# A change to a kernel

A Trainium2 kernel in raw Bass. Each change is traced through the code before it is run; then its result is given, and at the end why.

## The inputs

From the reference program:

~~~python
D_MODEL = 2048
BATCH = 1
SEQ = 256
DEPTH = 1
S5_WIDTH = D_MODEL // 2
S5_GROUP = 16
S5_GROUPS = S5_WIDTH // S5_GROUP
S5_STATE = 64
S5_DT_MIN = 0.001
S5_DT_MAX = 0.1
DN_HEADS = 8
DN_DK = 128
DN_DV = 128
DN_QK_WIDTH = DN_HEADS * DN_DK
DN_V_WIDTH = DN_HEADS * DN_DV
DN_CONV = 4
DN_CHUNK = 64
DN_DT_MIN = 0.001
DN_DT_MAX = 0.1
FFN_DIM = 5632
FFN_CONV = 3
NORM_EPS = 1e-6
OFF_U = S5_WIDTH
OFF_QKV = OFF_U + 2 * DN_QK_WIDTH + DN_V_WIDTH
OFF_Z = OFF_QKV + DN_V_WIDTH
OFF_BETA = OFF_Z + DN_HEADS
OFF_ALPHA = OFF_BETA + DN_HEADS
OFF_GS = OFF_ALPHA + D_MODEL
N_IN = OFF_GS + D_MODEL
SPLITS = [OFF_U, OFF_QKV, OFF_Z, OFF_BETA, OFF_ALPHA, OFF_GS]
GRID_W = 64
CTX_LEN = 256
D_MIX = D_MODEL
D_ATTN = D_MIX // 2
D_RWKV = D_MIX - D_ATTN
HEAD_DIM = 64
N_HEADS_A = D_ATTN // HEAD_DIM
N_KV_HEADS = 4
GQA_GROUP = N_HEADS_A // N_KV_HEADS
WINDOW = 128
BLOCK = 128
BAND = BLOCK + 2 * WINDOW
ROPE_BASE = 10000.0
RWKV_HEAD = 64
N_HEADS_R = D_RWKV // RWKV_HEAD
def setup_inputs(seed=0):
    out = dict(first_inputs(seed))
    for name, value in second_inputs(seed + 1).items():
        if name != "x":
            out[name + "_2"] = value
    return out
def setup_inputs(seed=0):
    import zlib
    import numpy as np
    out = dict(_drawn_inputs(seed))
    spreads = {}
    factors = {'mix_norm_w': 4.271,
     's5_log_dt': 38.352,
     's5_a_re': 64.0,
     's5_a_im': 38.128,
     's5_b_re': 52.584,
     's5_b_im': 54.912,
     's5_c_re': 53.32,
     's5_c_im': 53.736,
     'dn_norm_w': 8.0,
     'ffn_norm_w': 3.855,
     'final_norm_w': 2.742,
     'ada_b_2': 2.781,
     'norm1_g_2': 5.249,
     'norm2_g_2': 26.113,
     'attn_sink_2': 8.0,
     'w_up_2': 13.557,
     'k_k_2': 200.0,
     'k_a_2': 5.173,
     'lnx_g_2': 172.43,
     'lnx_b_2': 200.0,
     'w0_2': 3.664}
    for name, (base, spread) in spreads.items():
        noise = np.random.default_rng([zlib.crc32(name.encode()), seed]).standard_normal(out[name].shape)
        drawn = base * np.exp(spread * noise) if base else spread * noise
        out[name] = jnp.asarray(drawn.astype(out[name].dtype))
    for name, factor in factors.items():
        out[name] = (out[name] * factor).astype(out[name].dtype)
    return out
~~~

## The kernel

This version passes the check below. Parts that the changes do not touch are left out, as marked.

~~~python
import concourse.bass as bass
from concourse import mybir
from contextlib import ExitStack, contextmanager
import numpy as np
F32 = mybir.dt.float32
F32R = mybir.dt.float32r
U32 = mybir.dt.uint32
ALU = mybir.AluOpType
ACT = mybir.ActivationFunctionType
AX = mybir.AxisListType
ds = bass.ds
P = 128
# ... lines 13 to 30 left out
class Steps:
    def __init__(self, sem, names):
        self.sem, self.names, self.k = sem, names, 0
    def did(self, name):
        assert self.names[self.k % len(self.names)] == name, (self.names[self.k % len(self.names)], name)
        self.k += 1
        return self.sem
    def at(self, i, name):
        return self.sem, i * len(self.names) + (self.names.index(name) + 1)
    def before(self, i, bodies=1):
        return self.sem, i * (bodies * len(self.names))
# ... lines 42 to 60 left out
COL, _c0 = {}, 0
for _n, _c in PARAMS:
    COL[_n] = _c0
    _c0 += _c
NPAR = _c0
def program(nc, d):
    ctx = ExitStack()
    with ctx:
        base = (nc.sbuf_base + 63) // 64 * 64
        def sb(name, shape, offset, dt=F32):
            return nc.alloc_sbuf_tensor_at(name, [P] + list(shape), dt, offset=base + int(offset * KB))
        def sem(name):
            return ctx.enter_context(nc.semaphore(name))
        def steps(name, names):
            return Steps(sem(name), names.split())
# ... lines 76 to 79 left out
        par = sb("par", [NPAR], 80)
# ... lines 81 to 91 left out
        H0, A0, TMP = 87.75, 119.75, 191.75
# ... lines 93 to 95 left out
        def pcol(name, n=0, width=1):
            return par[:, COL[name] + n:COL[name] + n + width]
# ... lines 98 to 158 left out
        pa = [ctx.enter_context(nc.psum_tensor(f"pa{n}", [P, 512], F32)) for n in range(4)]
# ... lines 160 to 230 left out
        def norm_act(act, n, x=x):
            for q in range(4):
                act.activation(hf[:, 4 * q:4 * q + 4, :], x[:, 4 * q:4 * q + 4, :], ACT.Square)\
                   .then_inc(na.did(f"sq{q}"), 1)
            act.wait_ge(*nv.at(n, "var"))
            act.activation(rstd[:], var[:], ACT.Sqrt).then_inc(na.did("sqrt"), 1)
        def norm_pe(pe, n):
            for q in range(4):
                pe.wait_ge(*na.at(n, f"sq{q}"))
                for t in range(4 * q, 4 * q + 4):
                    mm = pe.matmul(pa[0][:, 0:T], ones[:], hf[:, t, :], start=t == 0, stop=t == KD - 1)
            mm.then_inc(np_.did("sum"), 1)
        def norm_dve(dve, n, w, out, x=x):
            dve.wait_ge(*np_.at(n, "sum"))
            dve.tensor_scalar(var[:], pa[0][:, 0:T], 1.0 / D, EPS, ALU.mult, ALU.add)\
               .then_inc(nv.did("var"), 1)
            dve.wait_ge(*na.at(n, "sqrt"))
            dve.reciprocal(rstd[:], rstd[:]).then_inc(nv.did("rec"), 1)
            dve.wait_ge(*nv.at(n, "rec"))
# ... lines 250 to 279 left out
        def settle(eng):
            eng.sem_inc(settled, 1)
# ... lines 282 to 314 left out
        mrg_v, mrg_a, mrg_lo = steps("mrg_v", "sum"), sem("mrg_hi"), sem("mrg_lo")
# ... lines 316 to 369 left out
        def s5_coef_act(act):
            act.activation(s_w[:, 0, :], pcol("log_dt", 0, 32), ACT.Exp).then_inc(s5ca.did("dt"), 1)
# ... lines 372 to 375 left out
            act.activation(s_w[:, 7, :], s_w[:, 3, :], ACT.Sin, scale=0.5).then_inc(s5ca.did("half"), 1)
# ... lines 377 to 408 left out
        def s5_pool(pool):
            with pool.Fori(0, 8) as i:
                pool.wait_ge(*s5p.before(i))
                settle(pool)
                pool.dma_start(s_bt[:], d["s5_b"][ds(i, 1)].rearrange("a p r n -> p (a r) n")).then_inc(s5_in, 16)
                pool.wait_ge(*s5v.before(i))
                settle(pool)
                pool.dma_start(s_ct[:], d["s5_c"][ds(i, 1)].rearrange("a p q r n -> p (a q) r n")).then_inc(s5_ct_in, 16)
        def s5_act(act):
            with act.Fori(0, 8) as i:
                act.wait_ge(*s5v.before(i))
                act.wait_ge(*s5p.before(i))
                settle(act)
                act.activation(s_u[:], u[:, ds(i, 1), :], ACT.Copy).then_inc(s5a.did("u"), 1)
                for q in range(4):
                    b = q % 2
                    act.wait_ge(*s5v.at(i, f"f2_{q}"))
                    act.wait_ge(*(s5v.at(i, f"x1_{q - 2}") if q >= 2 else s5v.before(i)))
# ... lines 427 to 430 left out
                    act.wait_ge(*(s5a.at(i, f"cos_{q - 1}") if q else s5a.before(i)))
                    act.activation(s_hs[:], s_fr[:, b, :], ACT.Sin, scale=PI_IN).then_inc(s5a.did(f"hs_{q}"), 1)
# ... lines 433 to 443 left out
        def s5_dve(dve):
            def turns(i, q):
                th = s_w[:, 5, ds(i * 4 + q, 1)]
                dve.wait_ge(*(s5v.at(i, f"f2_{q - 1}") if q else s5v.before(i)))
# ... lines 448 to 451 left out
                dve.wait_ge(*(s5a.at(i, f"hs_{q - 2}") if q >= 2 else s5a.before(i)))
                dve.scalar_tensor_tensor(s_fr[:, q % 2, :], s_io[:], th, s_rd[:], ALU.mult, ALU.subtract)\
                   .then_inc(s5v.did(f"f2_{q}"), 1)
            with dve.Fori(0, 8) as i:
                turns(i, 0)
                dve.wait_ge(s5_ct_in, i * 16 + 16)
                for q in range(4):
# ... lines 459 to 466 left out
                    dve.wait_ge(*s5p.before(i))
# ... lines 468 to 489 left out
                    dve.wait_ge(*(s5p.at(i, f"y_{q - 2}") if q >= 2 else s5p.before(i)))
# ... lines 491 to 496 left out
                dve.wait_ge(*s5a.before(i))
                dve.scalar_tensor_tensor(s_y[:], s_u[:], par[:, ds(i + COL["s5_d"], 1)], pa[2][:, 0:T],
                                         ALU.mult, ALU.add).then_inc(s5v.did("y"), 1)
        def s5_pe(pe):
            def readout(i, q):
                pe.wait_ge(*s5v.at(i, f"x2_{q}"))
                if q == 0:
                    pe.wait_ge(*s5v.before(i))
# ... lines 505 to 507 left out
            with pe.Fori(0, 8) as i:
                pe.wait_ge(*s5a.at(i, "u"))
                pe.wait_ge(s5_in, i * 16 + 16)
                for q in range(4):
                    r = slice(32 * q, 32 * q + 32)
                    pe.wait_ge(*(s5v.at(i, f"v1_{q - 2}") if q >= 2 else s5v.before(i)))
# ... lines 514 to 524 left out
        def unit_act(act, n, base_t):
            with act.Fori(0, 4) as i:
                act.wait_ge(*l2v.before(i + 4 * n))
                settle(act)
                act.activation(d_sq[:], qkv[:, ds(i * 2 + base_t, 2), :], ACT.Square).then_inc(l2a.did("sq"), 1)
                act.wait_ge(*l2v.at(i + 4 * n, "eps"))
                act.activation(d_rn[:], d_rn[:], ACT.Sqrt).then_inc(l2a.did("sqrt"), 1)
                if n == 0:
                    ada_act(act, i + 16, 0)
        def unit_pe(pe, n):
            with pe.Fori(0, 4) as i:
                pe.wait_ge(*l2a.at(i + 4 * n, "sq"))
                pe.wait_ge(*l2v.before(i + 4 * n))
                pe.matmul(pa[0][:], ones[:], d_sq[:], start=True, stop=True).then_inc(l2p.did("sum"), 1)
# ... lines 539 to 542 left out
        def unit_dve(dve, n, base_t, scale):
            with dve.Fori(0, 4) as i:
                j = i + 4 * n
                dve.wait_ge(*l2p.at(j, "sum"))
                dve.tensor_scalar(d_rn[:], pa[0][:].rearrange("p (a t) -> p a t", a=2), EPS, scale,
                                  ALU.add, ALU.mult).then_inc(l2v.did("eps"), 1)
                dve.wait_ge(*l2a.at(j, "sqrt"))
                dve.reciprocal(d_rn[:], d_rn[:]).then_inc(l2v.did("rec"), 1)
                dve.wait_ge(*l2v.at(j, "rec"))
# ... lines 552 to 554 left out
        def rows_act(act):
# ... lines 556 to 560 left out
            act.activation(d_el[H8, 0, 0:1], pcol("a_log")[H8], ACT.Exp).then_inc(rwa.did("ea"), 1)
# ... lines 562 to 649 left out
        def dn_act(act):
            with act.Fori(0, 4) as i:
                act.wait_ge(*dnv.before(i))
# ... lines 653 to 658 left out
                act.wait_ge(*dnp.at(i, "vt"))
                settle(act)
                for a in range(2):
                    for t in range(2):
                        m = a * 2 + t
                        last = act.activation(d_bv[:, m, :], pa[3][:, m * P:m * P + P], ACT.Copy,
                                              scale=d_cols[:, t, 1, ds(i * 2 + a, 1)])
# ... lines 666 to 672 left out
                act.activation(d_qg[:], pa[2][:].rearrange("p (a t) -> p a t", a=2), ACT.Square)\
                   .then_inc(dna.did("sq"), 1)
                act.wait_ge(*dnv.at(i, "var"))
                act.activation(d_kg[:], d_kg[:], ACT.Sqrt).then_inc(dna.did("sqrt"), 1)
                ada_act(act, i + ADA_DN, 1)
        def dn_dve(dve):
            def b2(n):
                return pa[n][:].rearrange("p (a t) -> p a t", a=2)
            with dve.Fori(0, 4) as i:
                dve.wait_ge(*dnv.before(i))
# ... lines 683 to 710 left out
                dve.wait_ge(*dnp.at(i, "kk"))
                dve.tensor_tensor(i_a[:], b4(0), i_a[:], ALU.mult).then_inc(dnv.did("at"), 1)
                dve.tensor_tensor(d_at[:], d_e1[:], bc4(masks[:, 7:8, :]), ALU.mult).then_inc(dnv.did("aqm"), 1)
                dve.wait_ge(*dnv.at(i, "aqm"))
                dve.wait_ge(*dnp.at(i, "kq"))
                dve.tensor_tensor(d_at[:], b4(2), d_at[:], ALU.mult).then_inc(dnv.did("aq"), 1)
                dve.memset(d_s[:], 0.0).then_inc(dnv.did("init"), 1)
                dve.wait_ge(*dnv.at(i, "init"))
# ... lines 719 to 732 left out
                dve.wait_ge(*dnp.at(i, "sum"))
                dve.tensor_scalar(d_kg[:], b2(0), 1.0 / P, EPS, ALU.mult, ALU.add).then_inc(dnv.did("var"), 1)
                dve.wait_ge(*dna.at(i, "sqrt"))
                dve.reciprocal(d_kg[:], d_kg[:]).then_inc(dnv.did("rec"), 1)
                dve.wait_ge(*dnv.at(i, "rec"))
                dve.scalar_tensor_tensor(d_kb[:], b2(2), pcol("dn_norm"), d_kg[:], ALU.mult, ALU.mult)\
# ... lines 739 to 742 left out
        def dn_pe(pe):
# ... lines 744 to 748 left out
            with pe.Fori(0, 4) as i:
# ... lines 750 to 757 left out
                each(lambda a, t, m, s: pe.matmul(pa[0][:, m], d_k[:, a, s], d_kb[:, a, s], start=True, stop=True), "kk")
                pe.wait_ge(*dna.at(i, "q"))
                each(lambda a, t, m, s: pe.matmul(pa[2][:, m], d_k[:, a, s], d_q[:, a, s], start=True, stop=True), "kq")
                pe.wait_ge(*dnv.at(i, "kd"))
                each(lambda a, t, m, s: pe.transpose(pa[3][:, m], d_v[:, a, s], ident[:]), "vt")
                pe.wait_ge(*dnv.at(i, "init"))
                settle(pe)
# ... lines 765 to 768 left out
                for c in range(NCH):
# ... lines 770 to 777 left out
                    settle(pe)
# ... lines 779 to 790 left out
                    ada_chunk_dn(pe, i, c)
                pe.wait_ge(*dna.at(i, "sq"))
                pe.matmul(pa[0][:], ones[:], d_qg[:], start=True, stop=True).then_inc(dnp.did("sum"), 1)
                ada_columns(pe, i + ADA_DN)
        xc = sb("xc", [KD, T], A0 + 32)
        hc_hi = sb("hc_hi", [KD, T], A0, F32R)
        hc_lo = sb("hc_lo", [KD, T], A0 + 16, F32R)
        T2 = 2 * T
        zk = sb("zk", [8, T2], A0 + 32)
        zv = sb("zv", [8, T2], A0 + 48)
        zl = sb("zl", [2, T2], A0 + 64)
        kv = sb("kv", [4, T2], A0 + 68)
        zg = sb("zg", [2, T], A0 + 76)
        zr = sb("zr", [8, T], A0)
        q = sb("q", [8, T], A0 + 8)
        ts0 = sb("ts0", [28], A0 + 78)
        t_cos = sb("t_cos", [T], H0)
        t_sin = sb("t_sin", [T], H0 + 1)
# ... lines 809 to 811 left out
        t_s = sb("t_s", [4, T2], H0 + 4.5)
        t_v = sb("t_v", [4, T], H0 + 12.5)
        t_band = sb("t_band", [2, T2], H0 + 16.5)
# ... lines 815 to 819 left out
        k_s, k_a = pair("k_s", [T2], H0, 2), pair("k_a", [T2], H0 + 4, 2)
        k_kd = sb("k_kd", [T2], H0 + 8)
        k_cs = sb("k_cs", [T2], H0 + 10)
        k_gi = sb("k_gi", [T2], H0 + 12)
        k_gp = sb("k_gp", [T2], H0 + 14)
        j_a, j_t = pair("j_a", [4, P], H0, 2), pair("j_t", [4, P], H0 + 4, 2)
        j_tt, j_p = pair("j_tt", [4, P], H0 + 8, 2), pair("j_p", [4, P], H0 + 12, 2)
        k_kk = sb("k_kk", [T2], H0 + 16)
        k_vt = sb("k_vt", [4, P], H0 + 18)
        k_g, k_bh, k_kh = (pair(n, [T2], H0 + o, 2) for n, o in (("k_g", 20), ("k_bh", 24), ("k_kh", 28)))
        R2, R3, R4, RAW = A0 + 16, A0 + 68, A0 + 78.25, 32
        k_ah = pair("k_ah", [T2], R2, 2)
# ... lines 832 to 836 left out
        k_x = sb("k_x", [T], R2 + 13)
        k_bo = sb("k_bo", [T], R2 + 14)
        k_ln = sb("k_ln", [T], R2 + 15)
        k_masks = sb("k_masks", [10, P], R3)
        k_bd = sb("k_bd", [P], R3 + 5)
# ... lines 842 to 847 stand in the diff
        o_lo = sb("o_lo", [KD, T], H0 + 16, F32R)
        def order(e):
            return range(NCH) if e == 0 else range(NCH - 1, -1, -1)
        xc_in = sem("xc_in")
        mix_set = sem("mix_set")
        att_in, rwk_in = sem("att_in"), sem("rwk_in")
        k_up_in, k_gate_in = sem("k_up_in"), sem("k_gate_in")
        rop = steps("rope_pe", "rot")
        rov = steps("rope_dve", "sin cos add")
        vtp, vta = sem("att_v_pe"), sem("att_v_act")
        ata = steps("att_act", "q p0 p1 p2 p3 e t0 t1 t2 t3 o")
        atv = steps("att_dve", "s0 s1 s2 s3 m0 m1 m2 m3 c n d den r g0 g1 g2 g3")
        atp = steps("att_pe", "s0 s1 s2 s3 t0 t1 t2 t3 o")
        low_a = sem("low_act")
# ... lines 862 to 887 stand in the diff
        def mix_scales(dve, link, row, scale, g):
            link(dve.scalar_tensor_tensor(nscale[:, row, :], scale, 1.0, pcol(g, 0, KD), ALU.add, ALU.mult))
        def project2(pe):
            def piece(rnd, k, o, half, wide, turn):
                tiles = [(s, half * 8 + s) for s in range(8)]
# ... lines 893 to 897 left out
                for n, (s, t) in enumerate(tiles):
                    hi, lo = (w[:, k % 4, s * P:s * P + P] for w in (w_hi, w_lo))
                    for w, ctx_in, lat_in, last in ((lo, hc_hi, h_hi, False), (hi, hc_lo, h_lo, False),
# ... lines 901 to 905 left out
                        mm = pe.matmul(po[o % 4][:, T:T2], w, lat_in[:, t, :], start=False, stop=end,
# ... lines 907 to 916 left out
        def shifted(dve, out, src, n, wide, at, inc):
# ... lines 918 to 925 left out
            dve.scalar_tensor_tensor(out[P0 + a], src[P0 + b], par[:, ds_of(COL["ts_prev"], n)], out[P0 + a],
                                     ALU.mult, ALU.add).then_inc(shift_sum, 1)
            dve.wait_ge(shift_sum, at + 2)
            dve.scalar_tensor_tensor(out[P0 + b], src[P0 + a], par[:, ds_of(COL["ts_next"], n)], out[P0 + b],
# ... lines 930 to 933 left out
        def rope_pe(pe, n0, tile, count):
            for j in range(count):
                pe.wait_ge(*rov.before(n0 + j))
# ... lines 937 to 958 left out
        def att_pe(pe, g):
            with pe.Fori(0, 4) as i:
                b = i + 4 * g
                pe.wait_ge(*ata.at(b, "q"))
                pe.wait_ge(*atv.before(b))
# ... lines 964 to 982 left out
        def att_act(act, g):
            with act.Fori(0, 4) as i:
                b = i + 4 * g
                act.wait_ge(*ata.before(b))
# ... lines 987 to 1000 left out
        def att_dve(dve, g):
            with dve.Fori(0, 4) as i:
# ... lines 1003 to 1005 left out
                dve.wait_ge(*ata.before(b))
# ... lines 1007 to 1020 left out
                dve.reciprocal(st[2], st[2]).then_inc(atv.did("r"), 1)
# ... lines 1022 to 1025 left out
        def ffn_up_act(act, phase, f, round_act):
            def body(i, rnd, k):
# ... lines 1028 to 1035 left out
                if k % 4 == 3:
                    act.wait_ge(ff_prod, j + (KF * f + 1))
                    settle(act)
                    act.activation(f_hi[:, ds(j, 1), :], conv_v[:], ACT.Copy).then_inc(ff_hi, 1)
            round_act(act, phase, 22, body)
        def ffn_up_dve(dve, phase, f, round_dve, conv):
            def body(i, rnd, k):
                o, j = k // 2, i * 2 + k // 4
                w = lambda n: par[:, ds(i * 4 + (COL["ffn_conv"] + 88 * n + o), 1)]
# ... lines 1045 to 1097 left out
        def rk_pool(pool):
# ... lines 1099 to 1103 left out
            with pool.Fori(1, 8) as j:
                pool.wait_ge(*rkp.at(j - 1, "a1"))
                settle(pool)
                load(j, 0, k_up_in)
                pool.wait_ge(*rkp.before(j))
                settle(pool)
                load(j, 2, k_gate_in)
        def rk_act(act):
            with act.Fori(0, 8) as j:
# ... lines 1113 to 1120 stand in the diff
                    then(act.activation(k_s[e][:], bank[e][0][:], ACT.Sigmoid, bias=par[:, ds(j + (COL["w0"] + 8 * e), 1)]),
                         f"s{e}")
                    act.wait_ge(*rkp.at(j, f"a{e}"))
                    settle(act)
                    then(act.activation(k_a[e][:], bank[e][1][:], ACT.Sigmoid, bias=par[:, ds(j + (COL["a0"] + 8 * e), 1)]),
                         f"a{e}")
                act.wait_ge(*rkp.at(j, "vt"))
                then(act.activation(k_vt[:], b4(3), ACT.Copy), "vt")
                for e in range(2):
                    act.wait_ge(*rkv.at(j, f"sm{e}"))
                    then(act.activation(k_g[e][:], k_cs[:], ACT.Exp, scale=-DECAY), f"g{e}")
                    then(act.activation(k_gi[:], k_cs[:], ACT.Exp, scale=DECAY), f"gi{e}")
                    then(act.activation(k_gp[:], k_gp[:], ACT.Exp, scale=-DECAY), f"gp{e}")
                    act.wait_ge(*rkp.at(j, f"bt{e}"))
                    then(act.activation(k_bt[e][:], quarters(bank[e][2]), ACT.Copy), f"bt{e}")
                    act.wait_ge(*rkp.at(j, f"kt{e}"))
                    then(act.activation(k_kt[e][:], quarters(bank[e][3]), ACT.Copy), f"kt{e}")
                for x in "cl":
                    for e in range(2):
                        act.wait_ge(*rkp.at(j, f"nv{e}{x}"))
                        act.activation(k_nv[e][:], bank[e][1][:, 0:T].rearrange("p (n c) -> p n c", n=2), ACT.Copy)\
                           .then_inc(rka.did(f"nv{e}{x}"), 1)
                    for s in range(NCH):
                        for e in range(2):
                            c = order(e)[s]
# ... lines 1146 to 1157 stand in the diff
                    ins.then_inc(rkv.did(name), 1)
                    dve.wait_ge(*rkv.at(j, name))
                def signal(ins, name):
                    ins.then_inc(rkv.did(name), 1)
                def scale(name, e=0):
                    return par[:, ds(j + (COL[name] + 8 * e), 1)]
                def tile(v, lat=False):
# ... lines 1165 to 1178 stand in the diff
                        dve.wait_ge(*rka.at(j, "gi0"))
                    s, b = (k_s[e][:], k_cs[:]) if e == 0 else (k_s[e][:, ::-1], k_cs[:, ::-1])
                    then(dve.tensor_tensor_scan(b, k_rst[:], s, 0.0, ALU.mult, ALU.add), f"cs{e}")
                    signal(dve.tensor_tensor(k_gp[:], k_cs[:], k_s[e][:], ALU.subtract), f"sm{e}")
                    dve.wait_ge(*rka.at(j, f"a{e}"))
                    then(dve.tensor_scalar(k_kd[:], k_a[e][:], 1.0, scale("k_a"), ALU.subtract, ALU.mult), f"t{e}")
                    then(dve.scalar_tensor_tensor(k_kd[:], k_kd[:], 1.0, tile(zk), ALU.add, ALU.mult), f"kd{e}")
                    then(dve.tensor_tensor(k_bh[e][:], k_kk[:], k_a[e][:], ALU.mult), f"b0{e}")
                    dve.wait_ge(*rka.at(j, f"gp{e}"))
                    signal(dve.tensor_tensor(k_bh[e][:], k_bh[e][:], k_gi[:], ALU.mult), f"b1{e}")
                    signal(dve.tensor_tensor(k_kh[e][:], k_kd[:], k_gi[:], ALU.mult), f"kh{e}")
                    signal(dve.tensor_tensor(k_ah[e][:], k_kk[:], k_gp[:], ALU.mult), f"ah{e}")
                    bo = k_bo if e == 0 else k_x
                    then(dve.scalar_tensor_tensor(bo[:], k_kd[:, T:T2], scale("r_k"), tile(zr), ALU.mult, ALU.mult), f"bo{e}")
                then(dve.tensor_tensor(k_bo[:], k_bo[:], k_x[:], ALU.add), "bo2")
                for x in "cl":
                    for e in range(2):
                        m = 6 + 2 * e
                        dve.wait_ge(*rkp.at(j, f"im{e}{x}"))
                        signal(dve.tensor_tensor(j_a[e][:], quarters(bank[e][0]), bc4(k_masks[:, 6:7, :]), ALU.mult),
                               f"im{e}{x}")
                        dve.wait_ge(*rkp.at(j, f"nt{e}{x}"))
                        signal(dve.tensor_tensor(k_nt[e][:], quarters(bank[e][1]), bc4(k_masks[:, m:m + 1, :]), ALU.mult),
                               f"nt{e}{x}")
                        if x == "l":
                            m = bc4(k_masks[:, m + 1:m + 2, :])
                            dve.wait_ge(*rkp.at(j, f"ab{e}{x}"))
                            signal(dve.tensor_tensor(k_ab[e][:], quarters(bank[e][2]), m, ALU.mult), f"ab{e}{x}")
                            dve.wait_ge(*rkp.at(j, f"ak{e}{x}"))
                            signal(dve.tensor_tensor(k_ak[e][:], quarters(bank[e][3]), m, ALU.mult), f"ak{e}{x}")
                    if x == "c":
                        dve.memset(k_S[0][:], 0.0)
# ... lines 1211 to 1216 stand in the diff
                            c = order(e)[s]
                            r, n = half(c % 2), c // 2
                            dve.wait_ge(*rkp.at(j, f"ks{e}{x}{c}"))
                            dve.wait_ge(*rka.at(j, f"nv{e}{x}"))
                            signal(dve.tensor_tensor(k_ur[e][r], k_nv[e][r, n, :], bank[e][0][r, 0:P], ALU.subtract),
                                   f"ur{e}{x}{c}")
                        for e in range(2):
                            c = order(e)[s]
                            end = off(x) + c * C + (C - 1 if e == 0 else 0)
                            g = k_g[e][:, end:end + 1]
                            dve.wait_ge(*rkp.at(j, f"st{e}{x}{c}"))
                            then(dve.scalar_tensor_tensor(k_st[e][:], bank[e][3][:, 0:P], g, k_bd[:], ALU.mult, ALU.mult),
                                 f"sa{e}{x}{c}")
# ... lines 1230 to 1235 stand in the diff
                then(dve.tensor_tensor(k_y[:], po[2][:, 0:T], k_y[:], ALU.add), "y1")
                dve.wait_ge(*rkp.at(j, "mean"))
                then(dve.scalar_tensor_tensor(k_y[:], pa[0][:, 0:T], -1.0 / 64, k_y[:], ALU.mult, ALU.add), "yc")
                dve.wait_ge(*rkp.at(j, "var"))
                then(dve.tensor_scalar(k_ln[:], pa[0][:, 0:T], 1.0 / 64, 64e-5, ALU.mult, ALU.add), "eps2")
                dve.wait_ge(*rka.at(j, "sqrt2"))
                then(dve.reciprocal(k_ln[:], k_ln[:]), "rec2")
                then(dve.tensor_tensor(k_y[:], k_y[:], k_ln[:], ALU.mult), "n1")
                then(dve.tensor_scalar(k_y[:], k_y[:], scale("lnx_g"), scale("lnx_b"), ALU.mult, ALU.add), "n2")
                dve.wait_ge(*rkp.at(j, "bonus"))
                then(dve.tensor_tensor(k_x[:], pa[2][:, 0:T], tile(zv, True), ALU.mult), "bv")
                then(dve.tensor_tensor(k_y[:], k_y[:], k_x[:], ALU.add), "add")
                then(dve.tensor_tensor(tile(zr), pa[1][:, 0:T], k_y[:], ALU.mult), "out")
# ... lines 1249 to 1256 stand in the diff
                          .then_inc(rkp.did("sa"[n] + str(e)), 1)
                pe.wait_ge(*rkv.at(j, "vs"))
                for n in range(4):
                    mm = pe.transpose(pa[3][:, n * P:n * P + P], k_bh[1][:, n * P:n * P + P], ident[:])
                mm.then_inc(rkp.did("vt"), 1)
                for e in range(2):
                    pe.wait_ge(*rkv.at(j, f"b1{e}"))
                    for n in range(4):
                        mm = pe.transpose(bank[e][2][:, n * P:n * P + P], k_bh[e][:, n * P:n * P + P], ident[:])
                    mm.then_inc(rkp.did(f"bt{e}"), 1)
                    pe.wait_ge(*rkv.at(j, f"kh{e}"))
                    if e == 0:
                        pe.wait_ge(*rka.at(j, "vt"))
                    for n in range(4):
                        mm = pe.transpose(bank[e][3][:, n * P:n * P + P], k_kh[e][:, n * P:n * P + P], ident[:])
                    mm.then_inc(rkp.did(f"kt{e}"), 1)
                pe.wait_ge(*rkv.at(j, "bo1"))
                pe.wait_ge(*rka.at(j, "kt1"))
                for x in "cl":
                    if x == "l":
                        pe.wait_ge(*rkv.at(j, "rh1"))
                    for a in range(2):
                        for e in range(2):
# ... lines 1280 to 1283 left out
                            if a:
                                pe.wait_ge(*rkp.at(j, f"head{e}{x}"))
                            for out, (name, w, m) in zip(bank[e], products_of):
# ... lines 1287 to 1292 left out
                                if a:
                                    mm.then_inc(rkp.did(f"{name}{e}{x}"), 1)
                            if a == 0:
                                mm.then_inc(rkp.did(f"head{e}{x}"), 1)
                    for e in range(2):
                        pe.wait_ge(*rkv.at(j, f"nt{e}{x}"))
                        for a in range(2):
                            for n in range(2):
                                o = n * P + 64 * a
                                mm = pe.matmul(bank[e][1][:, o:o + 64], k_nt[e][:, 2 * a + n, :],
# ... lines 1303 to 1309 stand in the diff
                    settle(pe)
                    n_inv = j * 2 + (x == "l")
                    invert_pe(pe, n_inv, jinv)
                    for s in range(NCH):
                        for e in range(2):
# ... lines 1315 to 1318 left out
                            else:
                                pe.wait_ge(*rkv.at(j, f"sb{e}{x}{order(e)[s - 1]}"))
                            pe.matmul(bank[e][0][r, 0:P], k_ah[e][:, off(x) + c * C:off(x) + c * C + C], k_S[e][:],
                                      start=True, stop=True).then_inc(rkp.did(f"ks{e}{x}{c}"), 1)
                        for e in range(2):
# ... lines 1324 to 1326 left out
                            pe.wait_ge(*rkv.at(j, f"ur{e}{x}{c}"))
                            settle(pe)
# ... lines 1329 to 1331 left out
                            mm.then_inc(rkp.did(f"u{e}{x}{c}"), 1)
                        for e in range(2):
# ... lines 1334 to 1336 left out
                            pe.wait_ge(*rka.at(j, f"u{e}{x}{c}"))
                            if x == "l":
# ... lines 1339 to 1346 left out
                                mm.then_inc(rkp.did(f"y{e}{x}{c}"), 1)
                            pe.matmul(bank[e][3][:, 0:P], k_bt[e][r, blk, :], k_u[e][r], start=True, stop=False)
                            pe.matmul(bank[e][3][:, 0:P], k_kt[e][r, blk, :], k_vt[r, blk, :], start=False, stop=True)\
                              .then_inc(rkp.did(f"st{e}{x}{c}"), 1)
                pe.wait_ge(*rkv.at(j, "y1"))
                pe.matmul(pa[0][:, 0:T], k_bd[:], k_y[:], start=True, stop=True).then_inc(rkp.did("mean"), 1)
                pe.wait_ge(k_gate_in, j * 16 + 16)
                pe.matmul(pa[1][:, 0:T], k_w[:, 2, :], zg[:, 0, :], start=True, stop=False)
                pe.matmul(pa[1][:, 0:T], k_w[0:32, 3, :], zg[0:32, 1, :], start=False, stop=True)\
                  .then_inc(rkp.did("gate"), 1)
                pe.matmul(pa[2][:, 0:T], k_bd[:], k_bo[:], start=True, stop=True).then_inc(rkp.did("bonus"), 1)
                pe.wait_ge(*rka.at(j, "sq2"))
                pe.matmul(pa[0][:, 0:T], k_bd[:], k_ln[:], start=True, stop=True).then_inc(rkp.did("var"), 1)
        def after_rwkv(sp):
            sp.wait_ge(*rkp.before(8))
            sp.wait_ge(*rka.before(8))
            sp.wait_ge(*rkv.before(8))
# ... lines 1364 to 1371 left out
        def block2_pool(pool):
# ... lines 1373 to 1377 left out
            pool.wait_ge(*ata.before(8))
            pool.wait_ge(*atp.before(8))
            for t, n in ((k_masks, "masks"), (k_bd, "k_bd"), (k_rst, "k_rst")):
                pool.dma_start(t[:], d[n]).then_inc(rwk_in, 16)
            rk_pool(pool)
        def block2_act(act, round_act):
# ... lines 1384 to 1390 left out
            def on_kv(i, rnd, k):
                if k % 2:
                    act.wait_ge(used, rnd * 8 + k + 1)
                    settle(act)
                    act.activation(kv[:, ds(k // 2, 1), :], po[k // 2][:], ACT.Copy).then_inc(free[k // 2], 1)
            def on_q(i, rnd, k):
                if k % 2:
                    act.wait_ge(used, rnd * 8 + k + 1)
                    settle(act)
# ... lines 1400 to 1405 left out
            round_act(act, "w_in2", 2, on_q, 8)
            act.wait_ge(*rov.before(10))
            att_v_act(act)
            att_act(act, 0)
            att_act(act, 1)
# ... lines 1411 to 1416 stand in the diff
                for m in range(2):
                    s = slice(8 * n + 4 * m, 8 * n + 4 * m + 4)
                    act.activation(o_hi[:, s, :], src[:, 4 * m:4 * m + 4, :], ACT.Copy).then_inc(sa.did(f"hi{2 * n + m}"), 1)
            round_act(act, "w_out2", 4, nothing)
            all_freed(act, "ffn_up2")
# ... lines 1422 to 1427 left out
        def block2_dve(dve, round_dve, conv):
# ... lines 1429 to 1439 left out
            link(dve.tensor_tensor(ts0[:], pcol("ts_prev", 0, 28), pcol("ts_next", 0, 28), ALU.add))
            link(dve.tensor_scalar(ts0[:], ts0[:], -1.0, 1.0, ALU.mult, ALU.add))
            def shift_round(dst, n0, base_n, at0, wide=True):
                def body(i, rnd, k):
                    if k % 2:
                        o = k // 2
                        dve.wait_ge(used, rnd * 8 + k + 1)
                        w = T2 if wide else T
# ... lines 1448 to 1451 left out
            def low_round(i, rnd, k):
                if k % 2:
# ... lines 1454 to 1457 left out
                    shifted(dve, out, po[o][:, 0:T2 if o < 2 else T], slice(n, n + 1), o < 2, i * 8 + (32 + 2 * o), free[o])
            nothing = lambda i, rnd, k: None
            round_dve(dve, "w_in2", 2, shift_round(zk, 0, 0, 0))
            round_dve(dve, "w_in2", 2, shift_round(zv, 0, 8, 16), 2)
# ... lines 1462 to 1466 left out
            all_freed(dve, "w_out2")
            rope_dve(dve, 0, lambda j: kv[:, j, T:T2], 2)
            rope_dve(dve, 2, lambda j: q[:, j, :], 8)
            dve.wait_ge(vta, 2)
# ... lines 1471 to 1476 stand in the diff
                    s = slice(8 * n + 4 * m, 8 * n + 4 * m + 4)
                    dve.wait_ge(*sa.at(4, f"hi{2 * n + m}"))
                    dve.tensor_tensor(o_lo[:, s, :], src[:, 4 * m:4 * m + 4, :], o_hi[:, s, :].bitcast(F32), ALU.subtract)\
                       .then_inc(sv.did(f"lo{2 * n + m}"), 1)
# ... lines 1481 to 1494 left out
            norm_dve(dve, 6, lambda t: pcol("final2", t), x)
        def block2_pe(pe):
# ... lines 1497 to 1503 left out
            rope_pe(pe, 0, lambda j: kv[:, j, T:T2], 2)
            rope_pe(pe, 2, lambda j: q[:, j, :], 8)
            att_v_pe(pe)
            pe.wait_ge(vta, 2)
            att_pe(pe, 0)
# ... lines 1509 to 1514 stand in the diff
            project(pe, "ffn_up2", 22, h_hi, h_lo, 16, split=5)
            pe.wait_ge(ff_lo, 2 * KF)
            project_down(pe, "ffn_down2")
            norm_pe(pe, 6)
# ... lines 1519 to 1543 left out
        def _(sp):
            sp.dma_start(cv[:], d["c"]).then_inc(cv_in, 16)
            sp.dma_start(par[:], d["params"]).then_inc(par_in, 16)
# ... lines 1547 to 1565 left out
        def _(act):
# ... lines 1567 to 1620 left out
            act.wait_ge(*s5v.before(8))
            act.wait_ge(*s5p.before(8))
# ... lines 1623 to 1626 left out
            act.wait_ge(*dnv.before(4))
# ... lines 1628 to 1630 left out
            def on_glu(i, rnd, k):
                if k % 2:
                    act.wait_ge(used, rnd * 8 + k + 1)
                    act.wait_ge(*glu_v.before(i * 4 + k // 2))
                    act.activation(sg[:, 0, :], evacuate(k % 4), ACT.Sigmoid).then_inc(free[k % 4], 1)
            round_act(act, "glu", 4, on_glu)
            def on_merge(i, rnd, k):
                act.wait_ge(*mrg_v.at(i * 8 + k, "sum"))
# ... lines 1639 to 1652 left out
        def _(dve):
# ... lines 1654 to 1671 left out
            def conv(dve, out, bank, w, taps, at):
                src = po[bank]
                ins = dve.tensor_scalar(out, src[:, 0:T], w(taps - 1), None, ALU.mult)
                for n, j in enumerate(range(taps - 2, -1, -1)):
# ... lines 1676 to 1678 left out
                    ins = dve.scalar_tensor_tensor(out[:, s:T], src[:, 0:T - s], w(j), out[:, s:T],
# ... lines 1680 to 1719 left out
            def on_merge(i, rnd, k):
                n = i * 8 + k
                dve.wait_ge(used, rnd * 8 + k + 1)
                dve.wait_ge(*mrg_v.before(n))
# ... lines 1724 to 1727 left out
                dve.tensor_tensor(g, g, sg[:, 1, :], ALU.add).then_inc(mrg_v.did("sum"), 1)
# ... lines 1729 to 1747 left out
        def _(pe):
# ... lines 1749 to 1761 left out
            pe.wait_ge(*s5v.before(8))
            unit_pe(pe, 0)
            unit_pe(pe, 1)
            pe.wait_ge(*l2v.before(8))
# ... lines 1766 to 1787 left out
def constants():
# ... lines 1789 to 1794 left out
    before = same & (t[:, None] < t[None, :])
# ... lines 1796 to 1923 left out
~~~

## The check

Each version is built for the chip and then run in the instruction-level simulator with its race detector on. The run must end, and the outputs must be finite and agree with the reference within bounds. A version can fail by a data race, a semaphore race, a deadlock, NaN or inf, wrong values, a read of memory that it has not written, or a refusal by the build. The simulator fills memory that was never written with NaN and refuses most reads of bytes that still belong to an earlier tile.

## Change 1, to the kernel above

~~~diff
--- before.py
+++ after.py
@@ -842,6 +842,8 @@
         k_w = sb("k_w", [4, P], R3 + 5.5)
         k_rst = sb("k_rst", [T2], R4)
         k_nt = pair("k_nt", [4, P], R4 + 2.75, 2)
+        zk_next = sb("zk_next", [8, T2], A0 + 34)
+        k_nrm = sb("k_nrm", [T2], R4 + 6.75)
         k_bt, k_kt, k_ab, k_ak = (pair(n, [4, P], RAW + o, 2)
                                   for n, o in (("k_bt", 0), ("k_kt", 4), ("k_ab", 8), ("k_ak", 12)))
         o_hi = sb("o_hi", [KD, T], H0, F32R)
@@ -862,26 +864,27 @@
         def turns_of(x, names):
             return " ".join(n.format(e=e, x=x, c=order(e)[s]) for s in range(NCH) for group in names
                             for e in range(2) for n in group)
-        rka = steps("rk_a", "sqrt s0 a0 s1 a1 vt "
+        rka = steps("rk_a", "s0 a0 s1 a1 vt "
                     + " ".join(f"g{e} gi{e} gp{e} bt{e} kt{e}" for e in range(2)) + " "
-                    + " ".join(f"nv0{x} nv1{x} " + turns_of(x, [["u{e}{x}{c}"]]) for x in "cl")
+                    + " ".join(f"nv0{x} nv1{x} " + turns_of(x, [["u{e}{x}{c}"]]) + (" sqrt" if x == "c" else "") for x in "cl")
                     + " y0 sq2 sqrt2")
-        rkv = steps("rk_v", "kq sq vs eps rec kk "
+        rkv = steps("rk_v", "vs "
                     + " ".join(f"cs{e} sm{e} t{e} kd{e} b0{e} b1{e} kh{e} ah{e} bo{e}" for e in range(2))
                     + " bo2 "
                     + " ".join((" ".join(f"im{e}{x} nt{e}{x}" + (f" ab{e}{x} ak{e}{x}" if x == "l" else "")
-                                         for e in range(2))) + (" init " if x == "c" else " ")
+                                         for e in range(2))) + (" init kq sq eps " if x == "c" else " ")
                                + turns_of(x, [["ur{e}{x}{c}"], ["sa{e}{x}{c}", "sb{e}{x}{c}"]])
-                               + (" rh0 rh1" if x == "c" else "") for x in "cl")
+                               + (" rec kk rh0 rh1" if x == "c" else "") for x in "cl")
                     + " y1 yc eps2 rec2 n1 n2 bv add out")
-        rkp = steps("rk_p", "sum s0 a0 s1 a1 vt bt0 kt0 bt1 kt1 "
+        rkp = steps("rk_p", "s0 a0 s1 a1 vt bt0 kt0 bt1 kt1 "
                     + " ".join(f"head0{x} head1{x} "
                                + " ".join(f"im{e}{x} nt{e}{x}" + (f" ab{e}{x} ak{e}{x}" if x == "l" else "")
-                                          for e in range(2)) + f" nv0{x} nv1{x} "
+                                          for e in range(2)) + f" nv0{x} nv1{x} " + ("sum " if x == "c" else "")
                                + turns_of(x, [["ks{e}{x}{c}"], ["u{e}{x}{c}"],
                                               (["y{e}{x}{c}"] if x == "l" else []) + ["st{e}{x}{c}"]])
                                for x in "cl")
                     + " mean gate bonus var")
+        k0a, k0v, k0p = steps("k0_act", "sqrt"), steps("k0_dve", "kq sq eps rec kk"), steps("k0_pe", "sum")
         bank = (pa, po)
         jinv = [(sem(f"jinv_pe{e}"), sem(f"jinv_dve{e}"), (j_a[e][:], j_t[e][:], j_tt[e][:], j_p[e][:]), bank[e],
                  "tt" if e == 0 else "t") for e in range(2)]
@@ -1113,8 +1116,6 @@
                 def then(ins, name):
                     ins.then_inc(rka.did(name), 1)
                     act.wait_ge(*rka.at(j, name))
-                act.wait_ge(*rkv.at(j, "eps"))
-                then(act.activation(k_gi[:], k_gi[:], ACT.Sqrt), "sqrt")
                 for e in range(2):
                     act.wait_ge(*rkp.at(j, f"s{e}"))
                     settle(act)
@@ -1146,12 +1147,26 @@
                             r = half(c % 2)
                             act.wait_ge(*rkp.at(j, f"u{e}{x}{c}"))
                             act.activation(k_u[e][r], bank[e][1][r, 0:P], ACT.Copy).then_inc(rka.did(f"u{e}{x}{c}"), 1)
+                    if x == "c":
+                        act.wait_ge(*rkv.at(j, "eps"))
+                        act.activation(k_nrm[:], k_nrm[:], ACT.Sqrt).then_inc(rka.did("sqrt"), 1)
                 act.wait_ge(*rkp.at(j, f"y0l{NCH - 1}"))
                 then(act.activation(k_y[:], pa[2][:, 0:T], ACT.Copy), "y0")
                 act.wait_ge(*rkv.at(j, "yc"))
                 then(act.activation(k_ln[:], k_y[:], ACT.Square), "sq2")
                 act.wait_ge(*rkv.at(j, "eps2"))
                 then(act.activation(k_ln[:], k_ln[:], ACT.Sqrt), "sqrt2")
+        def first_keys_dve(dve):
+            dve.tensor_scalar(k_kk[:], zk[:, 0, :], pcol("k_k"), None, ALU.mult).then_inc(k0v.did("kq"), 1)
+            dve.wait_ge(*k0v.at(0, "kq"))
+            dve.tensor_tensor(k_nrm[:], k_kk[:], k_kk[:], ALU.mult).then_inc(k0v.did("sq"), 1)
+            dve.wait_ge(*k0p.at(0, "sum"))
+            dve.tensor_scalar(k_nrm[:], pa[2][:], 1e-12, None, ALU.max).then_inc(k0v.did("eps"), 1)
+            dve.wait_ge(*k0a.at(0, "sqrt"))
+            dve.reciprocal(k_nrm[:], k_nrm[:]).then_inc(k0v.did("rec"), 1)
+            dve.wait_ge(*k0v.at(0, "rec"))
+            dve.tensor_tensor(k_kk[:], k_kk[:], k_nrm[:], ALU.mult).then_inc(k0v.did("kk"), 1)
+            dve.wait_ge(*k0v.at(0, "kk"))
         def rk_dve(dve):
             with dve.Fori(0, 8) as j:
                 def then(ins, name):
@@ -1165,14 +1180,7 @@
                     w = v[:, ds(j, 1), T:T2] if lat else v[:, ds(j, 1), :]
                     return w.rearrange("p a t -> p (a t)")
                 dve.wait_ge(*rkp.before(j))
-                then(dve.tensor_scalar(k_kk[:], tile(zk), scale("k_k"), None, ALU.mult), "kq")
-                signal(dve.tensor_tensor(k_gi[:], k_kk[:], k_kk[:], ALU.mult), "sq")
                 signal(dve.tensor_copy(k_bh[1][:], tile(zv)), "vs")
-                dve.wait_ge(*rkp.at(j, "sum"))
-                then(dve.tensor_scalar(k_gi[:], pa[2][:], 1e-12, None, ALU.max), "eps")
-                dve.wait_ge(*rka.at(j, "sqrt"))
-                then(dve.reciprocal(k_gi[:], k_gi[:]), "rec")
-                then(dve.tensor_tensor(k_kk[:], k_kk[:], k_gi[:], ALU.mult), "kk")
                 for e in range(2):
                     dve.wait_ge(*rka.at(j, f"s{e}"))
                     if e:
@@ -1211,6 +1219,13 @@
                         dve.memset(k_S[1][:], 0.0).then_inc(rkv.did("init"), 1)
                         dve.wait_ge(*rkv.at(j, "init"))
                         settle(dve)
+                        then(dve.tensor_scalar(k_kk[:], tile(zk_next), par[:, ds(j + (COL["k_k"] + 1), 1)], None, ALU.mult),
+                             "kq")
+                        signal(dve.tensor_tensor(k_nrm[:], k_kk[:], k_kk[:], ALU.mult), "sq")
+                        dve.wait_ge(*rkp.at(j, "sum"))
+                        dve.tensor_scalar(k_nrm[:], pa[2][:], 1e-12, None, ALU.max).then_inc(rkv.did("eps"), 1)
+                        dve.wait_ge(*rkv.at(j, "eps"))
+                        settle(dve)
                     invert_dve(dve, j * 2 + (x == "l"), jinv, k_masks)
                     for s in range(NCH):
                         for e in range(2):
@@ -1230,6 +1245,9 @@
                             signal(dve.scalar_tensor_tensor(k_S[e][:], k_S[e][:], g, k_st[e][:], ALU.mult, ALU.add),
                                    f"sb{e}{x}{c}")
                     if x == "c":
+                        dve.wait_ge(*rka.at(j, "sqrt"))
+                        then(dve.reciprocal(k_nrm[:], k_nrm[:]), "rec")
+                        signal(dve.tensor_tensor(k_kk[:], k_kk[:], k_nrm[:], ALU.mult), "kk")
                         for e in range(2):
                             signal(dve.tensor_tensor(k_rh[e][:], tile(zr), k_g[e][:, T:T2], ALU.mult), f"rh{e}")
                 dve.wait_ge(*rka.at(j, "y0"))
@@ -1249,8 +1267,8 @@
         def rk_pe(pe):
             with pe.Fori(0, 8) as j:
                 pe.wait_ge(k_up_in, j * 16 + 16)
-                pe.wait_ge(*rkv.at(j, "sq"))
-                pe.matmul(pa[2][:], k_bd[:], k_gi[:], start=True, stop=True).then_inc(rkp.did("sum"), 1)
+                pe.wait_ge(*rkv.before(j))
+                settle(pe)
                 for e in range(2):
                     for n in range(2):
                         pe.matmul(bank[e][n][:], k_w[half(e), n, :], zl[half(e), n, :], start=True, stop=True)\
@@ -1303,7 +1321,10 @@
                                                k_vt[:, n + (2 if x == "l" else 0), half(a)], start=True, stop=True)
                         mm.then_inc(rkp.did(f"nv{e}{x}"), 1)
                     if x == "c":
-                        pe.wait_ge(*rkv.at(j, "init"))
+                        pe.wait_ge(*rkv.at(j, "sq"))
+                        pe.matmul(pa[2][:], k_bd[:], k_nrm[:], start=True, stop=True).then_inc(rkp.did("sum"), 1)
+                    if x == "c":
+                        pe.wait_ge(*rkv.at(j, "eps"))
                     else:
                         pe.wait_ge(*rkv.at(j, "ak1l"))
                     pe.wait_ge(*rka.at(j, f"nv1{x}"))
@@ -1411,6 +1432,8 @@
             act.activation(zl[:, 0, :], zl[:, 0, :], ACT.Tanh).then_inc(low_a, 1)
             act.activation(zg[:, 0, :], zg[:, 0, :], ACT.Sigmoid).then_inc(low_a, 1)
             act.activation(zg[:, 1, :], zg[:, 1, :], ACT.Sigmoid).then_inc(low_a, 1)
+            act.wait_ge(*k0v.at(0, "eps"))
+            act.activation(k_nrm[:], k_nrm[:], ACT.Sqrt).then_inc(k0a.did("sqrt"), 1)
             rk_act(act)
             act.wait_ge(*rkv.before(8))
             for n, src in enumerate((q, zr)):
@@ -1471,6 +1494,7 @@
             att_dve(dve, 0)
             att_dve(dve, 1)
             dve.wait_ge(rwk_in, 48)
+            first_keys_dve(dve)
             rk_dve(dve)
             for n, src in enumerate((q, zr)):
                 for m in range(2):
@@ -1509,6 +1533,9 @@
             att_pe(pe, 1)
             pe.wait_ge(low_a, 3)
             pe.wait_ge(rwk_in, 48)
+            pe.wait_ge(*k0v.at(0, "sq"))
+            pe.matmul(pa[2][:], k_bd[:], k_nrm[:], start=True, stop=True).then_inc(k0p.did("sum"), 1)
+            pe.wait_ge(*k0v.at(0, "eps"))
             rk_pe(pe)
             project(pe, "w_out2", 4, o_hi, o_lo, 16, split=4)
             norm_pe(pe, 5)
~~~

### Trace

1. The diff, in order.
 - `zk_next` [8, T2] at A0+34 overlays `zk`/`zv`. `k_nrm` [T2] sits at R4+6.75.
 - Name lists: `rka` moves `sqrt` to after the "c" turns. `rkv` drops `kq sq eps rec kk` from the head and places them around the "c" turns. `rkp` moves `sum` to after `nv1c`. New semaphores `k0a`, `k0v`, `k0p`.
 - `rk_act`: head sqrt removed, one added after the "c" turns.
 - `first_keys_dve` is new, on `k_kk`, `k_nrm`, `pa[2]`.
 - `rk_dve`: head normalisation removed; next-key work added after `init` and after the "c" turns.
 - `rk_pe`: head matmul replaced by `rkv.before(j)`; `sum` matmul into `pa[2]` added before inversion.
 - The block2 functions for Activation, Vector and Tensor gain the first-key steps.

2. Do the `did` orders match the lists?
 - Vector in "c": im0c nt0c im1c nt1c, init, kq, sq, eps, the ur/sa/sb turns, rec, kk, rh0, rh1. The list gives the same.
 - Activation: nv0c nv1c, u turns, sqrt, nv0l and so on. Same.
 - Tensor: head, im/nt, nv0c nv1c, sum, turns. Same.
 - `index` matches whole names, so `sqrt` and `sqrt2` stay distinct, as do `eps` and `eps2`. The assertion in `did` holds.

3. Places. T2 is 512 floats, 2 KiB.
 - `k_nt` covers R4+2.75 to R4+6.75, so `k_nrm` begins exactly at its end: A0+85 to A0+87, or 204.75 to 206.75 KiB above `base`. That end is 211,712 bytes.
 - Against 208 KiB = 212,992 bytes, 1,280 bytes remain for `base`. If the 16 KiB scratch lies below `base`, 222.75 KiB against 224 leaves the same 1,280. The exact `base` is not printed, nor are all tenants of that range; no conflict is visible.

4. Is `k_nrm` clear of the inversion? `j_a`, `j_t`, `j_tt`, `j_p` cover H0 to H0+16. The old `k_gi` at H0+12 would be overwritten there; `k_nrm` is elsewhere. `k_kk` is H0+16 to H0+18, just above `j_p` and below `k_vt` at H0+18. Both values survive the inversion between `eps` and `rec`.

5. What does `tile(zk_next)` read? `zk` starts at A0+32, so row j of `zk_next` is at A0+34+2j, which is row j+1 of `zk`. j=0 reads `zk[1]`, j=3 reads `zk[4]`, j=6 reads `zk[7]`. At j=7 it is A0+48, `zv[0]`: written by the `w_in2` shift rounds, finite, and used for a key that no trip consumes. The bytes are written under the names `zk` and `zv`, never under `zk_next`. Could that read be refused as another tile's data? The tensors are at fixed addresses, nothing releases `zk`, and the bytes wanted are exactly the ones it holds. The Trainium skill does not say how the simulator attributes ownership here, so a residual risk stays. The scale column `k_k`+1+j reaches `k_k`+8 at j=7, still inside `par` unless `k_k` closes PARAMS, which is not printed.

6. First keys. Vector waits `rwk_in` 48, writes `k_kk`, waits `kq`, writes `k_nrm`. Tensor waits `k0v` `sq`, writes `pa[2]`. Vector waits `sum`, overwrites `k_nrm`. Activation waits `eps`, takes the root in place. Vector waits `sqrt`, then `rec`, then `kk`. Every value passed across or within an engine has a wait. `k_bd` is loaded under `rwk_in`, which Tensor also awaits. No cycle: Activation needs only `eps`, and Tensor supplies `sum` before its own wait on it.

7. Which waits vanished at the trip head?
 - Tensor formerly waited `rkv` `sq` of trip j. It now waits `rkv.before(j)`, covering Vector's `out` of trip j−1. `out` follows `rec2`, which waited on `sqrt2`, so Activation is done as well; banks 0 and 1 of both sets are free for the `s`/`a` matmuls.
 - Activation formerly waited `eps`. It now waits `s0`, raised by Tensor after that `before(j)`. Its write of `k_s` at H0 thus follows Vector's last use of `j_a`. At j=0, `s0` follows `k0v` `eps`, so Vector has left attention.
 - Vector still has `rkp.before(j)` ahead of its copy to `k_bh[1]`.

8. Is `k_kk` overwritten too early in "c"? Within a trip, its printed readers before that write are `b0{e}` and `ah{e}`, all on Vector, followed by `then(... "bo1")` and `bo2`. `k_ah` already covers both halves, so the "l" part does not need the old keys. The write of the new key is ordered by those waits.

9. Is `kk`, signalled without a wait, visible to trip j+1? `rh0` and `rh1` do not read it. The later `then(... "y1")` waits a higher count on the same semaphore, covering `kk` before `b0` of the next trip.

10. `pa[2]` in "c". Its previous content is the `bt0` transpose, read by Activation; Tensor passed `rka` `kt1`, later than `bt0`. Of `im`, `nt`, `ab` and `ak`, only `im` and `nt` are produced in "c", and Vector reads those from banks 0 and 1; `nv` goes to bank 1, so bank 2 is idle before `sum`. Vector reads the sum after `rkp` `sum`; Tensor waits `eps` before `invert_pe` may reuse bank 2. The Trainium skill's PSUM page makes concurrent use of one bank and quadrant by two engines an error; these waits exclude it. The matmul is 512 fp32 columns, one bank.

11. `k_nrm` in the loop: Vector `sq`, Tensor read, Vector `eps` after `sum`, Activation root after `eps`, Vector `rec` after `sqrt`, then `kk`. The next `sq` is a trip later, after all of these.

12. Deadlock in "c"? Tensor awaits `sq`, which needs only the earlier im/nt signals. Vector then awaits `sum`, and Tensor awaits `eps`. Activation reaches `sqrt` after the u turns, which do not need it. Vector awaits `sqrt` before `rh1`; Tensor awaits `rh1` before "l". Every chain ends. `init` is now implied by the later `eps`.

13. Weighing. Every reuse has a printed wait and the arithmetic is the old arithmetic one trip earlier. The riskiest new access is the `zk_next` read, whose last trip falls on `zv[0]`; it stays in written, finite memory and its result is discarded. Its alias name and the narrow space above `k_nrm` are the remaining doubts. A pass is forecast.

Verdict before the run: it passes the check (chance of passing: 74 in 100).

### Result

The version read memory that it had not written, or went out of bounds.

~~~text
RuntimeError: Attempt to read data for sbuf tensor zk_next_198 (id: 155) accessed memory that's potentially conflicting with
  - zk_131 (line 71, 
~~~

## Trying a fix

Step 5 located this read. The message refuses `zk_next_198` (id 155) on bytes held by `zk_131`; its "line 71" belongs to `zk_131`, and the text is cut there. A repair can read `zk` and, in the last trip, `zv[0]` under the tensor that wrote them. One shared tensor supplies both.

~~~diff
--- before.py
+++ after.py
@@ -797,6 +797,6 @@
         hc_lo = sb("hc_lo", [KD, T], A0 + 16, F32R)
         T2 = 2 * T
-        zk = sb("zk", [8, T2], A0 + 32)
-        zv = sb("zv", [8, T2], A0 + 48)
+        zkv = sb("zkv", [16, T2], A0 + 32)
+        zk, zv, zk_next = zkv[:, 0:8, :], zkv[:, 8:16, :], zkv[:, 1:9, :]
         zl = sb("zl", [2, T2], A0 + 64)
         kv = sb("kv", [4, T2], A0 + 68)
@@ -843,5 +843,4 @@
         k_rst = sb("k_rst", [T2], R4)
         k_nt = pair("k_nt", [4, P], R4 + 2.75, 2)
-        zk_next = sb("zk_next", [8, T2], A0 + 34)
         k_nrm = sb("k_nrm", [T2], R4 + 6.75)
         k_bt, k_kt, k_ab, k_ak = (pair(n, [4, P], RAW + o, 2)
~~~

The 32 KiB of `zkv` are exactly the old bytes of `zk` and `zv`, so no space total or semaphore count moves. `zk_next` starts one row in and ends on row 8, written as `zv[0]`, so its reads belong to their writer. The new risk is that `zk` and `zv` are now views: a left-out use may need a tensor, or slicing a view with `ds` may differ. A value or race fault hidden behind the first refusal is also possible. Chance of passing: 80 in 100.

The patched version passed the check.

The run confirms that the shared allocation ends the refusal, that the views work in the left-out uses, and that no second fault shows; it was not run on a chip. The byte addresses, instructions and waits are those of the failing version, so the patch only quiets the check. It gives up no part of the change. Another place to mend is the `kq` read, which could index `zkv` at `j + 1` directly.

## Why change 1 failed

The deciding rule is the check's own: the simulator "refuses most reads of bytes that still belong to an earlier tile". Nothing printed writes through `zk_next` before `tile(zk_next)` reads it. Before the change the key was read as `tile(zk)`, under the name that had written it, so the rule was kept. On the printed lines only the checker objects: the bytes hold the next trip's keys, and at j=7 `zv[0]`, whose result no trip uses.

The trace in hindsight. Step 5 went wrong. It set down the deciding fact, "written under the names `zk` and `zv`, never under `zk_next`", then set it aside because "nothing releases `zk`, and the bytes wanted are exactly the ones it holds". It let address and contents decide and left the rest as a risk. The check's own text settles it: the bytes were last written under `zk`, with no write through `zk_next` since, so they still belong to `zk`, whatever they hold. Step 13 then named this very read the riskiest and forecast a pass.

Steps 3 and 9 hold, and the passing run of the patched version, which keeps `k_nrm` and the waits as they were, bears them out in the simulator.

To carry over. When a change adds a second tensor over bytes that another tensor wrote, check that the bytes of each read were last written under the name that reads them; for most reads, right addresses and contents alone do not satisfy this simulator, while a slice of the one shared allocation that wrote them does.
